# A change to a kernel

A Trainium2 kernel in raw Bass. Each change is traced through the code before it is run; then its result is given, and at the end why.

## The inputs

From the reference program:

~~~python
D_MODEL = 1024
BATCH = 1
SEQ = 1024
DEPTH = 1
GRID_W = 64
CTX_LEN = 256
EPS = 1e-6
CONV_CH = 256
CONV_WIDTH = 31
GDN_HEADS = 4
GDN_DK = 64
GDN_DV = 64
GDN_WIDTH = GDN_HEADS * GDN_DV
GDN_QKV = 2 * GDN_HEADS * GDN_DK + GDN_WIDTH
SHORT_CONV = 5
GDN_CHUNK = 64
HEAD_DIM = 64
ATTN_Q_HEADS = 8
ATTN_KV_HEADS = 2
ATTN_GROUP = ATTN_Q_HEADS // ATTN_KV_HEADS
ATTN_WIDTH = ATTN_Q_HEADS * HEAD_DIM
Q_BLOCK = 128
ROPE_THETA = 10000.0
MIX_WIDTH = CONV_CH + GDN_WIDTH + ATTN_WIDTH
N_GROUPS = 4
EXPERTS_PER_GROUP = 8
N_EXPERTS = N_GROUPS * EXPERTS_PER_GROUP
TOP_K = 2
D_EXPERT = 512
MOE_BLOCK = 128
IN_SIZES = (GDN_QKV, 2 * GDN_HEADS, 2 * GDN_HEADS,
            ATTN_KV_HEADS * HEAD_DIM, ATTN_KV_HEADS * HEAD_DIM,
            CONV_CH, CONV_CH, GDN_WIDTH, ATTN_WIDTH)
CTX_STATE_COLS = GDN_QKV + 4 * GDN_HEADS + 2 * ATTN_KV_HEADS * HEAD_DIM
D_IN = CTX_STATE_COLS + 2 * CONV_CH + GDN_WIDTH + ATTN_WIDTH
kernel_name = "hybrid_conv_deltanet_gqa_hmoe_dit"
~~~

The reference program's inputs, by name, type and shape:

~~~text
x: float32 [1, 1024, 1024]
c: float32 [1, 1024]
ctx: float32 [1, 256, 1024]
c_ctx: float32 [1024]
mod_w: float32 [1, 1024, 6144]
mod_b: float32 [1, 6144]
norm1_g: float32 [1, 1024]
norm2_g: float32 [1, 1024]
w_in: float32 [1, 1024, 2320]
conv_dw_w: float32 [1, 31, 256]
conv_dw_b: float32 [1, 256]
conv_ln_g: float32 [1, 256]
conv_ln_b: float32 [1, 256]
conv_pw_w: float32 [1, 256, 256]
conv_pw_b: float32 [1, 256]
gdn_conv_w: float32 [1, 5, 768]
gdn_a_log: float32 [1, 2, 4]
gdn_dt_bias: float32 [1, 2, 4]
gdn_norm_g: float32 [1, 64]
attn_q_norm_g: float32 [1, 64]
attn_k_norm_g: float32 [1, 64]
w_out: float32 [1, 1024, 1024]
router_group_w: float32 [1, 1024, 4]
router_group_b: float32 [1, 4]
router_expert_w: float32 [1, 1024, 32]
router_expert_b: float32 [1, 32]
expert_w_gate: float32 [1, 32, 1024, 512]
expert_w_up: float32 [1, 32, 1024, 512]
expert_w_down: float32 [1, 32, 512, 1024]
final_norm_g: float32 [1024]
~~~

## The kernel

This version passes the check below. Parts that the changes do not touch are left out, as marked.

~~~python
from contextlib import ExitStack
import concourse.bass as bass
from concourse import mybir
F32 = mybir.dt.float32
F32R = mybir.dt.float32r
I32 = mybir.dt.int32
U32 = mybir.dt.uint32
ALU = mybir.AluOpType
ACT = mybir.ActivationFunctionType
AX = mybir.AxisListType
P = 128
D = 1024
KT = D // P
L, LC = 1024, 256
NT, NCT = L // P, LC // P
TA = NT + NCT
TOK = L + LC
# ... lines 18 to 42 left out
def constants():
# ... lines 44 to 46 left out
    earlier = p < f
# ... lines 48 to 51 left out
    places = [np.repeat(np.resize(np.asarray(v), P)[:, None], P, axis=1) for v in rank_tables()]
    cst = np.concatenate([np.asarray(m, np.float32) for m in wide_masks + narrow + places], axis=1)
    row = np.repeat(np.arange(L // 64), 64).astype(np.float32)
    col = (np.arange(L) % 64).astype(np.float32)
    inv = (10000.0 ** (-np.arange(16, dtype=np.float32) / 16)).astype(np.float32)
    ang = np.stack([row[:, None] * inv, col[:, None] * inv], axis=1)
    cos = np.cos(ang).astype(np.float32)
    sin = np.sin(ang).astype(np.float32)
    ctab = np.stack([cos, cos], axis=2).reshape(L, 64)
    stab = np.stack([-sin, sin], axis=2).reshape(L, 64)
    rope = np.concatenate([ctab, stab], axis=1).astype(np.float32)
# ... lines 63 to 66 left out
def trunk(nc, x, c, ctx_in, c_ctx, mod_w, mod_b, norm1_g, norm2_g, w_in,
# ... lines 68 to 72 left out
    with ctx:
        live = []
        def sem(name):
            live.append(nc.alloc_semaphore(name))
            return live[-1]
# ... lines 78 to 85 left out
        psum = ctx.enter_context(nc.psum_tensor("psum", [P, 8, 512], F32))
        def at(kb, *dims, dt=F32):
            n = 1
            for d in dims:
                n *= d
            o = int(kb * 256)
            v = arena[:, o:o + n] if o < CUT else small[:, o - CUT:o - CUT + n]
            if dt != F32:
                v = v.bitcast(dt)
            if len(dims) == 2:
                v = v.rearrange("p (a b) -> p a b", a=dims[0])
            elif len(dims) == 3:
                v = v.rearrange("p (a b c) -> p a b c", a=dims[0], b=dims[1])
            elif len(dims) == 4:
                v = v.rearrange("p (a b c d) -> p a b c d", a=dims[0], b=dims[1], c=dims[2])
            return v
# ... lines 102 to 122 left out
        cvg = at(186.25, 2, L + CW - 1)
# ... lines 124 to 135 left out
        ropet, cacc, kn = at(149, NT, P), at(131, 2, L), at(51, TA, KVH, HD)
# ... lines 137 to 145 left out
        NX = 19 + NE + 5
        xn_dram = nc.dram_tensor("normed_rows", (L, D), F32).ap()
        y_dram = nc.dram_tensor("expert_out", (NX * P, D), F32).ap()
        gate_dram = nc.dram_tensor("gate_rows", (2, D), F32).ap()
        s_small, s_id = sem("s_small"), sem("s_id")
        s_x = [sem(f"s_x{i}") for i in range(TA)]
        s_w12, s_w12b, s_wkv, s_w3, s_modb = sem("s_w12"), sem("s_w12b"), sem("s_wkv"), sem("s_w3"), sem("s_modb")
        s_ring = [sem(f"s_ring{i}") for i in range(3)]
        s_pads, s_cs = sem("s_pads"), sem("s_cs")
        s_slice, s_modrow, s_cols, s_colv = sem("s_slice"), sem("s_modrow"), sem("s_cols"), sem("s_colv")
        s_gates = sem("s_gates")
        s_modA, s_modD, s_modC, s_row2 = sem("s_modA"), sem("s_modD"), sem("s_modC"), sem("s_row2")
        s_ssq, s_std, s_rstd, s_xn = sem("s_ssq"), sem("s_std"), sem("s_rstd"), sem("s_xn")
        s_pj, s_pja, s_pjd = sem("s_pj"), sem("s_pja"), sem("s_pjd")
        s_tap, s_tapt, s_tapv, s_col, s_gain, s_rope = (sem("s_" + n) for n in ("tap", "tapt", "tapv", "col", "gain", "rope"))
        s_pad2, s_sc, s_silu, s_conv = (sem("s_" + n) for n in ("pad2", "sc", "silu", "conv"))
        s_kv, s_ssk, s_stdk, s_kn = (sem("s_" + n) for n in ("kv", "ssk", "stdk", "kn"))
        s_sqp, s_ssq2, s_std2, s_rec, s_vq, s_pq = (sem("s_" + n) for n in ("sqp", "ssq2", "std2", "rec", "vq", "pq"))
        s_ones, s_mean, s_xc, s_sqc, s_var, s_lstd, s_lrec, s_ln, s_hc = (
            sem("s_" + n) for n in ("ones", "mean", "xc", "sqc", "var", "lstd", "lrec", "ln", "hc"))
        qn = qtok.rearrange("p t (h d) -> p t h d", d=HD)
        idr = at_r("ident_r", 88, P)
        attnT, convT = at(17, 4, L), at(33, 2, L)
# ... lines 169 to 179 left out
        s2_kt, s2_ktv, s2_ktl, s2_zo, s2_zk, s2_zero, s2_idr = (
            sem("s2_" + n) for n in ("kt", "ktv", "ktl", "zo", "zk", "zero", "idr"))
        s2_t, s2_qt, s2_a, s2_nm, s2_row, s2_rowv = (sem("s2_" + n) for n in ("t", "qt", "a", "nm", "row", "rowv"))
        s2_hi, s2_qs, s2_hi2, s2_qs2 = sem("s2_hi"), sem("s2_qs"), sem("s2_hi2"), sem("s2_qs2")
        s2_zrow, s2_fill, s2_pw = sem("s2_zrow"), sem("s2_fill"), sem("s2_pw")
        s2_st, s2_exp, s2_pv, s2_first, s2_add, s2_den, s2_rec, s2_o = (
            sem("s2_" + n) for n in ("st", "exp", "pv", "first", "add", "den", "rec", "o"))
        s2_part = sem("s2_part")
        s2_pwm, s2_out, s2_ev = sem("s2_pwm"), sem("s2_out"), sem("s2_ev")
# ... lines 189 to 220 left out
        def evac_jobs(eng, me, n0, n1):
            for n in range(n0, n1):
# ... lines 223 to 228 left out
                if kind == "xT":
                    a0, na = GROUPS[i]
                    dst, src = hT[:, j, a0 * P:(a0 + na) * P], b[:, 0:na * P]
                    if e == "A":
                        nc.scalar.activation(dst, src, ACT.Copy).then_inc(done, 1)
# ... lines 234 to 250 left out
                elif kind == "kv":
                    nc.scalar.activation(ab[:, i, :], b[:, 0:16], ACT.Copy)
# ... lines 253 to 261 left out
                if e == "A":
                    nc.scalar.activation(dst, src, ACT.Copy).then_inc(done, 1)
# ... lines 264 to 296 left out
        def conformer_step():
# ... lines 298 to 303 left out
            if j == 0:
                nc.vector.wait_ge(s_pjd, evacuated(27 + 4 * m, "D"))
                ins = nc.vector.tensor_scalar(cacc[:, m, :], cvg[:, m, 0:L], dwT[:, m, 0:1], ccol[:, 0, m:m + 1],
                                              ALU.mult, ALU.add)
            else:
                ins = nc.vector.scalar_tensor_tensor(cacc[:, m, :], cvg[:, m, j:j + L], dwT[:, m, j:j + 1],
# ... lines 310 to 333 left out
        def queries(act, n):
# ... lines 335 to 337 left out
            nc.scalar.activation(qT2[n % 4], psum[:, MISC, :], ACT.Copy).then_inc(s2_qt, 1)
# ... lines 339 to 363 left out
        def row_out(act, n):
# ... lines 365 to 367 left out
            nc.scalar.activation(qTm[n % 4], psum[:, MISC, :], ACT.Copy).then_inc(s2_rowv, 1)
# ... lines 369 to 422 left out
        def _(pool):
# ... lines 424 to 434 left out
            for v in (cvg[:, :, 0:15], cvg[:, :, 15 + L:30 + L]):
# ... lines 436 to 471 left out
        def _(act):
# ... lines 473 to 494 left out
            for j in range(2, 4):
                last = nc.scalar.activation(modrow[0:2, j * 512:(j + 1) * 512], psum[32 * j:32 * j + 2, 0, :], ACT.Copy)
# ... lines 497 to 509 left out
            nc.scalar.activation(idr, ident, ACT.Copy).then_inc(s2_idr, 1)
            act.wait_ge(s_ssk, 1)
            nc.scalar.activation(ssh[:, 64:84], ssh[:, 64:84], ACT.Sqrt, bias=eps_h[:, 0:1], scale=1.0 / HD).then_inc(s_stdk, 1)
            def keys_out(g0):
                for g in range(g0, g0 + 3):
# ... lines 515 to 517 left out
                    nc.scalar.activation(kTh[:, v, o:o + w], psum[:, g % 3, 0:w], ACT.Copy).then_inc(s2_ktv, 1)
# ... lines 519 to 837 left out
        def _(sp):
            sp.dma_start(wpw, conv_pw_w.rearrange("a (k p) n -> p (a k) n", p=P)).then_inc(s2_pw, 16)
            sp.wait_ge(s2_zrow, 1)
            sp.dma_start(y_dram.rearrange("(p b) (a n) -> p (b a) n", p=P, n=256),
                         zrow.unsqueeze(1).broadcast_to([P, NX * D // 256, 256])).then_inc(s2_fill, 16)
# ... lines 843 to 903 left out
        def _(act):
# ... lines 905 to 915 left out
            def raw_out(p):
                hh, m = divmod(p, QH // 2)
                act.wait_ge(s2_pv, KTL * (p + 1))
                nc.scalar.activation(attnT[:, m, hh * 512:(hh + 1) * 512], psum[:, 7, :], ACT.Copy).then_inc(s2_ev, 1)
# ... lines 920 to 1068 left out
        gdnT = at(57, 2, L)
# ... lines 1070 to 1081 left out
        early_dram = nc.dram_tensor("early_out", (2, L, 512), F32).ap()
# ... lines 1083 to 1089 left out
        def sems(names):
            return (sem("s3_" + n) for n in names.split())
# ... lines 1092 to 1097 left out
        s3_dlow, s3_dinc, s3_G, s3_Q, s3_L, s3_PT = sems("dlow dinc G Q L PT")
        s3_low = [sem("s3_low0"), sem("s3_low1")]
        s3_sys, s3_base, s3_back, s3_inv = ([sem(f"s3_{n}{g}") for g in range(2)] for n in ("sys", "base", "back", "inv"))
# ... lines 1101 to 1103 left out
        s3_esp, s3_est = ([sem(f"s3_{n}{i}") for i in range(2)] for n in ("esp", "est"))
# ... lines 1105 to 1129 left out
        def inverse_in(eng, g, n):
            s0, ns = SLOTS[g]
            v = (XT_all, X_all)[n]
            for m in range(8):
                rows = bass.AP(inv_h, ((n * 8 + m) * TA + 2 * s0) * 8 * 256, [[16, 16], [256, 16 * ns], [1, 16]])
# ... lines 1135 to 1138 left out
        def _(sp):
# ... lines 1140 to 1147 left out
            def collect(t):
                g = group(t)
                sp.wait_ge(s3_low[t % 2], 16 * (t // 2 + 1))
                for n in range(8):
                    q0 = t % 2 * 64 + n * 8
                    diagonal = bass.AP(low_h, t * P * 512 + n * 16 * 512 + n % 4 * 16, [[64, 8], [512, 16], [1, 16]])
# ... lines 1154 to 1276 left out
        def _(act):
            link = [0]
            def chain(ins):
                link[0] += 1
                bump(act, s3_a, ins, link[0])
            def tokens(t):
                act.wait_ge(s3_tr, 2 * t + 1)
                nc.scalar.activation(tok[:, t, 0:2].rearrange("p a h d -> p (a h d)"), psum[:, 2 * t % 4, :], ACT.Copy
# ... lines 1285 to 1300 left out
            nc.scalar.activation(v[:, :, 0], v[:, :, 0], ACT.Sqrt, bias=e2[:, 1:2], scale=float(HD))
            nc.scalar.activation(v[:, :, 1], v[:, :, 1], ACT.Sqrt, bias=e2[:, 0:1], scale=1.0).then_inc(s3_stdn, 1)
            def transposed(t):
# ... lines 1304 to 1309 left out
                nc.scalar.activation(kqT[:, t % 2, 0:na], psum[:, 0, 0:na * P].rearrange("p (a n) -> p a n", a=na), ACT.Copy)
                nc.scalar.activation(kbT[:, t % 2], psum[:, 1, :].rearrange("p (a n) -> p a n", a=4), ACT.Copy
# ... lines 1312 to 1317 left out
            def early_sums(e):
# ... lines 1319 to 1322 left out
                nc.scalar.activation(early_y(e), psum[:, EARLY_BANK[e], :], ACT.Copy).then_inc(s3_ey, 1)
# ... lines 1324 to 1336 left out
            for t in range(1, TA):
# ... lines 1338 to 1341 left out
                if t <= 5:
                    zeros = ident[:, 0:HD].unsqueeze(1).unsqueeze(1).broadcast_to([P, 2, 8, HD])
                    nc.scalar.activation(XT_all[:, 2 * t - 2:2 * t], zeros, ACT.Copy, scale=0.0).then_inc(s3_clear, 1)
# ... lines 1345 to 1363 left out
            def merged(t, level):
                act.wait_ge(s3_WT, 2 * t + 1 + level)
                for c_ in range(2):
                    last = nc.scalar.activation(WT_[half(c_), t % 2], bank(4 * (t % 2) + c_)[half(c_)], ACT.Copy)
                last.then_inc(s3_WTv, 1)
            def corner(t):
                act.wait_ge(s3_R32, t + 1)
                for c_ in range(2):
                    r = slice(64 * c_ + 32, 64 * c_ + 64)
                    last = nc.scalar.activation(X_all[r, t, 4:8, 0:32], bank(4 * (t % 2) + 2 + c_)[r, 4:8, 0:32], ACT.Copy)
                last.then_inc(s3_T1, 1)
            def outputs(t):
# ... lines 1376 to 1379 left out
                for c_ in range(2):
                    last = nc.scalar.activation(wT_all[:, t, :, half(c_)], bank(b0 + c_)[:, 0:4], ACT.Copy)
                last.then_inc(s3_wv, 1)
                if lat(t):
                    act.wait_ge(s3_u, t + 1)
                    for i in range(2):
                        last = nc.scalar.activation(qgT_all[:, t - NCT, 2 * i:2 * i + 2],
                                                    psum[:, b0 + i, 256:512].rearrange("p (h n) -> p h n", h=2), ACT.Copy)
# ... lines 1388 to 1398 left out
            def chain(ins):
                link[0] += 1
                bump(dve, s3_v, ins, link[0])
# ... lines 1402 to 1535 left out
        def _(pe):
# ... lines 1537 to 1653 left out
            def blocks(b, t, lhs, rhs, which=range(8)):
                for a in which:
# ... lines 1656 to 1744 left out
        xn = [at(4 * t if t < 4 else 25 + 4 * t, D) for t in range(NT)]
        fourth = ExitStack()
        b4 = fourth.enter_context(nc.Block())
        def sems4(names):
            return (sem("s4_" + n) for n in names.split())
# ... lines 1750 to 1753 left out
        s4_ssq, s4_rms, s4_rrms, s4_xn, s4_early0, s4_early1 = sems4("ssq rms rrms xn early0 early1")
# ... lines 1755 to 1793 left out
        def _(act):
            for i in range(4, STEPS):
                for d in range(2):
# ... lines 1797 to 1802 left out
                    nc.scalar.activation(o1s[r, i % 2].rearrange("p h n -> p (h n)"), psum[r, 4 + d, 0:256], ACT.Copy
# ... lines 1804 to 1806 left out
            for n in range(4):
                m, hh = divmod(n, 2)
                act.wait_ge(s4_yt, n + 1)
                nc.scalar.activation(gdnT[:, m, hh * 512:(hh + 1) * 512], psum[:, n, :], ACT.Copy).then_inc(s4_yv, 1)
# ... lines 1811 to 1820 left out
        def _(dve):
            link = [0]
            def chain(ins):
                link[0] += 1
                bump(dve, s4_v, ins, link[0])
# ... lines 1826 to 1871 left out
            def normalise(t):
# ... lines 1873 to 1877 left out
                nc.vector.tensor_scalar(xn[t], x1[:, t], rstd[:, t:t + 1], None, ALU.mult).then_inc(s4_xn, 1)
# ... lines 1879 to 1956 left out
            for n in range(4):
                m, hh = divmod(n, 2)
                for t in range(4):
                    last = nc.tensor.transpose(psum[:, n, t * P:(t + 1) * P],
                                               otok[:, hh * 4 + t, 2 * m:2 * m + 2].rearrange("p h n -> p (h n)"), ident)
                last.then_inc(s4_yt, 1)
            pe.wait_ge(s4_yv, 4)
            for n in range(2 * NT):
                if n >= 4:
                    pe.wait_ge(s4_ev, n - 3)
                    sums(n)
                project(n, late_k).then_inc(s4_mm, 1)
        fourth.close()
        retire_semaphores()
        STEPS6 = [BLOCKS6[b] for b in ORDER6]
        NS = len(STEPS6)
        LOOP_ROW = LOOP_BLOCK * P
        assert sorted(ORDER6) + [LOOP_BLOCK] == list(range(len(BLOCKS6)))
        owner6, final6 = {}, {}
        for s in range(NS):
            for h, (_, _, r) in enumerate(STEPS6[s]):
                owner6.setdefault(r, (s, h))
                final6[r] = s
        loop_rank = BLOCKS6[LOOP_BLOCK][0][2]
        def first_row(s):
            return ORDER6[s] * P
        h2T = at(101, 2, KT, 512)
        wr = at(97, KT, NG + NE)
        lgT = at(98.5, 2, 512)
        lg = at(162, NT, NG + NE)
        gpad, gmax = at(164, NT, 8), at(164.25, NT, 8)
        gidx, gidf = at(164.5, NT, 8, dt=U32), at(164.75, NT, 1)
        gexp, gsum = at(165, NT, NG), at(165.25, NT)
        inG, le = at(166, NT, NE), at(167, NT, NE)
        m1, i1 = at(168, NT, 8), at(168.25, NT, 8, dt=U32)
        m2, i2 = at(168.5, NT, 8), at(168.75, NT, 8, dt=U32)
        sel1, sel2, selS = at(169, NT, NE), at(170, NT, NE), at(171, NT, NE)
        before = at(172, NE, NT + 1)
        chosen, go_on = at(57, NE, NT + 1), at(58.5, NE, NT + 1)
        pos, late = at(174, NT, NE), at(175, NT, NE)
        more = at(176, NE, 8)
        cnt, key, over, nbs, bend, bst, zer = (at(177 + .125 * i, NE) for i in range(7))
        base_cap, diff, ranked = at(178, 2, NE), at(178.25, NE), at(178.375, NE)
        base, cap = base_cap[:, 0], base_cap[:, 1]
        gt, gt2, onehot = (at(179 + .125 * i, NE) for i in range(3))
        keyc, rkc, exf = at(179.5, 1), at(179.53125, 1), at(179.625, NE + 1)
        ended = at(57, NE, NE)
        blkf = at(184, NE)
        slf1, slf2 = at(184.75, NT), at(184.875, NT)
        e_row, g_row, j_row, b_row = at(186, NE), at(186.25, NE), at(186.5, 8), at(186.75, NE)
        rev_row, rev_col, e_col = at(187, NE), at(187.25, 1), at(187.3125, 1)
        rbias = at(188, NG + NE)
        early, ones5 = at(190, P), at(190.5, P)
        places = at(180, 2, P)
        i1f, i2f, e2, wsum = at(191.5, NT, 1), at(191.625, NT, 1), at(191.75, NT), at(191.875, NT)
        w1, w2 = at(202.5, NT), at(202.625, NT)
        slot1, slot2 = at(202.75, NT, dt=I32), at(202.875, NT, dt=I32)
        exs, loop_e, loop_n = at(203, NE, dt=I32), at(203.25, NE + 1, dt=I32), at(203.5, 1, dt=I32)
        NB = NX
        table, loop_rows, loop_mark = at(193, NB, dt=I32), at(193.5, 1, dt=I32), at(193.75, NE + 3)
        loop_zero = at(193.53125, 1, dt=I32)
        loop_y = at(193.5625, NE + 1, dt=I32)
        row_hot, blk, above = at(32, 2, NT, P), at(41, 2, NT, 2, NB), at(60.75, 2, NT, NB + 1)
        blk_id, blk_w = blk[:, :, :, 0], blk[:, :, :, 1]
        NL = NB - LOOP_ROW // P
# ... lines 2022 to 2027 stand in the diff
            return (sem("s5_" + n) for n in names.split())
        s5_wr, s5_early, s5_iota, s5_rows, s5_ex, s5_loop = sems5("wr early iota rows ex loop")
        s5_v, s5_t, s5_ta, s5_td = sems5("v t ta td")
# ... lines 2031 to 2044 stand in the diff
        done6 = {"G": s6_G, "U": s6_U, "D": s6_D}
        from6 = {"G": gw, "U": uw, "D": dw}
        order6 = []
        for s in range(NS + 1):
            for kind, u in (("G", s), ("U", s), ("D", s - 1)):
                if 0 <= u < NS:
                    order6 += [(kind, r) for h, (_, _, r) in enumerate(STEPS6[u]) if owner6[r] == (u, h)]
        order6.pop()
        def released(piece):
            kind, r = piece
            return 3 * final6[r] + {"G": 0, "U": 1, "D": 5}[kind]
        place6, held = {}, [None] * NR
        for piece in order6:
            slot = held.index(None) if None in held else min(range(NR), key=lambda i: released(held[i]))
            before_ = held[slot]
            place6[piece] = slot, (place6[before_][1] if before_ else 0) + 1, before_
            held[slot] = piece
        last_rank, next_rank = STEPS6[NS - 1][0][2], STEPS6[NS - 2][0][2]
        LOOP_SLOT = {kind: place6[kind, r][:2] for kind, r in (("G", last_rank), ("U", last_rank), ("D", next_rank))}
        assert all(held[slot] == (kind, last_rank if kind != "D" else next_rank) for kind, (slot, _) in LOOP_SLOT.items())
        final_slot = min((i for i in range(NR) if i not in [slot for slot, _ in LOOP_SLOT.values()]),
                         key=lambda i: released(held[i]))
        LAST_SLOT = final_slot, place6[held[final_slot]][1] + 1, held[final_slot]
        def expert_in(sp, kind, r):
            slot, n, before_ = place6[kind, r]
            ex = sp.value_load(exs[0:1, r:r + 1], min_val=0, max_val=NE - 1)
            if before_:
                sp.wait_ge(done6[before_[0]], final6[before_[1]] + 1)
            sp.dma_start(ring6[slot], from6[kind][:, bass.ds(ex, 1)].rearrange("p e f -> p (e f)")).then_inc(s6_w[slot], 16)
        EARLY6 = 5
        @b5.sync
        def _(sp):
            sp.dma_start(wr[:, :, 0:NG], router_group_w.rearrange("a (p k) n -> p (a k) n", p=P)).then_inc(s5_wr, 16)
            sp.dma_start(wr[:, :, NG:], router_expert_w.rearrange("a (p k) n -> p (a k) n", p=P)).then_inc(s5_wr, 16)
            sp.dma_start(rbias[:, 0:NG], drow(router_group_b)).then_inc(s5_wr, 16)
            sp.dma_start(rbias[:, NG:], drow(router_expert_b)).then_inc(s5_wr, 16)
            sp.dma_start(early, cst[:, M_EARLY * P:(M_EARLY + 1) * P]).then_inc(s5_early, 16)
            sp.dma_start(places, cst[:, M_PLACES:M_PLACES + 2 * P].rearrange("p (a n) -> p a n", a=2)).then_inc(s5_early, 16)
            for t in range(NT):
                sp.dma_start(xn_dram[t * P:(t + 1) * P, :], xn[t]).then_inc(s5_xn, 16)
            sp.wait_ge(s5_ex, 1)
            sp.wait_ge(s5_l, 2)
            for kind, r in order6[:EARLY6]:
                expert_in(sp, kind, r)
        @b5.gpsimd
        def _(pool):
            e = nc.gpsimd
            e.memset(zer, 0.0)
            e.memset(chosen[:, :, 0:1], 0.0)
            e.memset(go_on[:, :, 0:1], 0.0)
            e.memset(go_on[:, :, 1:], 1.0)
            e.memset(ones5, 1.0)
            e.memset(loop_zero, 0)
            e.memset(gpad, NEG)
            f = dict(allow_small_or_imprecise_dtypes=True)
            e.iota(e_row, [[1, NE]], base=0, channel_multiplier=0, **f)
            e.iota(g_row, [[1, NG], [0, EPG]], base=0, channel_multiplier=0, **f)
            e.iota(j_row, [[P, 8]], base=0, channel_multiplier=0, **f)
            e.iota(b_row, [[1, NE]], base=0, channel_multiplier=0, **f)
            e.iota(rev_row, [[-1, NE]], base=NE - 1, channel_multiplier=0, **f)
            e.iota(rev_col, [[0, 1]], base=NE - 1, channel_multiplier=-1, **f)
            e.iota(blk_edge, [[P, NB + 1]], base=0, channel_multiplier=0, **f)
            e.iota(lane_row, [[1, P]], base=0, channel_multiplier=0, **f)
            e.iota(tok_col, [[P, NT]], base=0, channel_multiplier=1, **f)
            e.iota(e_col, [[0, 1]], base=0, channel_multiplier=1, **f).then_inc(s5_iota, 1)
            e.iota(loop_y, [[1, NE + 1]], base=LOOP_ROW // P - 1, channel_multiplier=0, **f).then_inc(s5_iota, 1)
            pool.wait_ge(s5_iota, 2)
            e.iota(loop_y[:, 0:1], [[0, 1]], base=first_row(NS - 1) // P, channel_multiplier=0, **f).then_inc(s5_iota, 1)
        @b5.scalar
        def _(act):
            for n in range(2 * KT):
                hh, k = divmod(n, KT)
                if k % 2 == 0:
                    act.wait_ge(s5_t, n + 1)
                    nc.scalar.activation(h2T[:, hh, k], psum[:, n % 4, :], ACT.Identity, bias=colB2[:, k:k + 1],
                                         scale=colA2[:, k:k + 1]).then_inc(s5_ta, 1)
            act.wait_ge(s5_lt, 1)
            nc.scalar.activation(lgT[0:NG + NE, 0], psum[0:NG + NE, 4, :], ACT.Copy).then_inc(s5_lta, 1)
            act.wait_ge(s5_le, 1)
            nc.scalar.activation(gexp, gexp, ACT.Exp).then_inc(s5_exp, 1)
# ... lines 2125 to 2132 stand in the diff
        @b5.vector
        def _(dve):
            e = nc.vector
            link = [0]
            def chain(ins):
                link[0] += 1
                bump(dve, s5_v, ins, link[0])
            for n in range(2 * KT):
                hh, k = divmod(n, KT)
                if k % 2:
                    dve.wait_ge(s5_t, n + 1)
                    e.tensor_scalar(h2T[:, hh, k], psum[:, n % 4, :], colA2[:, k:k + 1], colB2[:, k:k + 1],
                                    ALU.mult, ALU.add).then_inc(s5_td, 1)
            ne = NG + NE
            dve.wait_ge(s5_lt, 1)
            e.tensor_copy(lgT[64:64 + ne, 1], psum[64:64 + ne, 5, :]).then_inc(s5_ltd, 1)
            dve.wait_ge(s5_wr, 64)
            dve.wait_ge(s5_iota, 1)
            for hh in range(2):
                dve.wait_ge(s5_l, hh + 1)
                last = e.tensor_tensor(lg[:, 4 * hh:4 * hh + 4], psum[:, 6 - 3 * hh, 0:4 * ne].rearrange("p (t n) -> p t n", t=4),
                                       rbias.unsqueeze(1).broadcast_to([P, 4, ne]), ALU.add)
            chain(last)
            chain(e.tensor_copy(gpad[:, :, 0:NG], lg[:, :, 0:NG]))
            for t in range(NT):
                last = e.max(gmax[:, t], gpad[:, t])
            chain(last)
            for t in range(NT):
                last = e.max_index(gidx[:, t], gmax[:, t], gpad[:, t])
            last.then_inc(s5_ord, 1)
            e.tensor_tensor(gexp, lg[:, :, 0:NG], gmax[:, :, 0:1].broadcast_to([P, NT, NG]), ALU.subtract
                            ).then_inc(s5_le, 1)
            dve.wait_ge(s5_ord, 1)
            chain(e.tensor_copy(gidf, gidx[:, :, 0:1]))
            grow = g_row.unsqueeze(1).broadcast_to([P, NT, NE])
            erow = e_row.unsqueeze(1).broadcast_to([P, NT, NE])
            chain(e.tensor_tensor(inG, grow, gidf.broadcast_to([P, NT, NE]), ALU.is_equal))
            chain(e.tensor_scalar(inG, inG, -NEG, NEG, ALU.mult, ALU.add))
            chain(e.tensor_tensor(le, lg[:, :, NG:], inG, ALU.add))
            for m, i, f_, sel in ((m1, i1, i1f, sel1), (m2, i2, i2f, sel2)):
                for t in range(NT):
                    last = e.max(m[:, t], le[:, t])
                chain(last)
                for t in range(NT):
                    last = e.max_index(i[:, t], m[:, t], le[:, t])
                chain(last)
                chain(e.tensor_copy(f_, i[:, :, 0:1]))
                chain(e.tensor_tensor(sel, erow, f_.broadcast_to([P, NT, NE]), ALU.is_equal))
                if sel is sel1:
                    chain(e.scalar_tensor_tensor(le, sel, NEG, le, ALU.mult, ALU.add))
            m1v, m2v = m1[:, :, 0], m2[:, :, 0]
            e.tensor_tensor(e2, m2v, m1v, ALU.subtract).then_inc(s5_le, 1)
            chain(e.tensor_tensor(selS, sel1, sel2, ALU.add))
            chain(e.tensor_copy(chosen[:, :, 1:], selS.rearrange("p t n -> p n t")))
            e.tensor_tensor_scan(before.rearrange("p n t -> p (n t)"), go_on.rearrange("p n t -> p (n t)"),
                                 chosen.rearrange("p n t -> p (n t)"), 0.0, ALU.mult, ALU.add).then_inc(s5_sel, 1)
            dve.wait_ge(s5_exp, 1)
            chain(e.tensor_reduce(gsum, gexp, AX.X, ALU.add))
            dve.wait_ge(s5_e2, 1)
            chain(e.tensor_scalar(wsum, e2, 1.0, None, ALU.add))
            chain(e.tensor_tensor(wsum, wsum, gsum, ALU.mult))
            chain(e.reciprocal(w1, wsum))
            chain(e.tensor_tensor(w2, w1, e2, ALU.mult))
            dve.wait_ge(s5_rank, 1)
            e.tensor_copy(cnt, psum[:, 7, 256:256 + NE])
            e.scalar_tensor_tensor(key, psum[:, 7, 256:256 + NE], float(NE), rev_row, ALU.mult, ALU.add)
            chain(e.scalar_tensor_tensor(keyc[0:NE], psum[0:NE, 7, 288:289], float(NE), rev_col[0:NE], ALU.mult, ALU.add))
            e.tensor_scalar(gt[0:NE], key[0:NE], keyc[0:NE, 0:1], None, ALU.is_lt).then_inc(s5_gt, 1)
            chain(e.tensor_scalar(gt2[0:NE], key[0:NE], keyc[0:NE, 0:1], None, ALU.is_gt))
            chain(e.tensor_reduce(rkc[0:NE], gt2[0:NE], AX.X, ALU.add))
            e.tensor_scalar(onehot[0:NE], e_row[0:NE], rkc[0:NE, 0:1], None, ALU.is_equal).then_inc(s5_hot, 1)
            dve.wait_ge(s5_rk, 1)
            e.tensor_scalar(ranked[0:NE], psum[0:NE, 6, 0:NE], e_col[0:NE, 0:1], None, ALU.is_equal).then_inc(s5_ranked, 1)
            dve.wait_ge(s5_exf, 1)
            e.tensor_copy(exf[0:1, 0:NE], psum[0:1, 5, 0:NE])
            e.tensor_copy(exs[0:1], psum[0:1, 5, 0:NE]).then_inc(s5_ex, 1)
            dve.wait_ge(s5_place, 1)
            chain(e.tensor_copy(base_cap, psum[:, 6, 64:64 + 2 * NE].rearrange("p (a n) -> p a n", a=2)))
            chain(e.tensor_tensor(over, cnt, cap, ALU.subtract))
            chain(e.tensor_tensor(more, over.unsqueeze(2).broadcast_to([P, NE, 8]),
                                  j_row.unsqueeze(1).broadcast_to([P, NE, 8]), ALU.is_gt))
            chain(e.tensor_reduce(nbs, more, AX.X, ALU.add))
            chain(e.tensor_tensor_scan(bend, nbs, zer, 0.0, ALU.add, ALU.add))
            chain(e.tensor_tensor(bst, bend, nbs, ALU.subtract))
            chain(e.scalar_tensor_tensor(diff, bst, float(P), cap, ALU.mult, ALU.subtract))
            chain(e.scalar_tensor_tensor(diff, diff, float(LOOP_ROW + P), base, ALU.add, ALU.subtract))
            def wide(row):
                return row.unsqueeze(1).broadcast_to([P, NT, NE])
            ranks = psum[:, 7, 0:NT * NE].rearrange("p (t n) -> p t n", t=NT)
            chain(e.tensor_tensor(late, ranks, wide(cap), ALU.is_ge))
            chain(e.tensor_tensor(late, late, wide(diff), ALU.mult))
            chain(e.tensor_tensor(pos, ranks, wide(base), ALU.add))
            chain(e.tensor_tensor(pos, pos, late, ALU.add))
            for sel, sf, slot in ((sel1, slf1, slot1), (sel2, slf2, slot2)):
                chain(e.tensor_tensor(sel, sel, pos, ALU.mult))
                chain(e.tensor_reduce(sf, sel, AX.X, ALU.add))
                e.tensor_copy(slot, sf).then_inc(s5_slot, 1)
            dve.wait_ge(s5_xn, 16 * NT)
            for n, (sf, w) in enumerate(((slf1, w1), (slf2, w2))):
                at_slot = sf.unsqueeze(2)
                chain(e.tensor_tensor(above[:, n], at_slot.broadcast_to([P, NT, NB + 1]),
                                      blk_edge.unsqueeze(1).broadcast_to([P, NT, NB + 1]), ALU.is_ge))
                e.tensor_tensor(blk_w[:, n], above[:, n, :, 0:NB], above[:, n, :, 1:NB + 1], ALU.subtract)
                chain(e.tensor_reduce(blk_no[:, n], above[:, n], AX.X, ALU.add))
                chain(e.tensor_scalar(blk_no[:, n], blk_no[:, n], -float(P), float(P), ALU.mult, ALU.add))
                chain(e.tensor_tensor(lane[:, n], sf, blk_no[:, n], ALU.add))
                e.tensor_tensor(blk_id[:, n], blk_w[:, n], tok_col.broadcast_to([P, NT, NB]), ALU.mult)
                chain(e.tensor_tensor(blk_w[:, n], blk_w[:, n], w.unsqueeze(2).broadcast_to([P, NT, NB]), ALU.mult))
                e.tensor_tensor(row_hot[:, n], lane[:, n].unsqueeze(2).broadcast_to([P, NT, P]),
                                lane_row.unsqueeze(1).broadcast_to([P, NT, P]), ALU.is_equal).then_inc(s5_lane, 1)
            dve.wait_ge(s5_lane, 2)
            chain(e.tensor_tensor(ended[0:1], bend[0:1].unsqueeze(1).broadcast_to([1, NE, NE]),
                                  b_row[0:1].unsqueeze(2).broadcast_to([1, NE, NE]), ALU.is_le))
            chain(e.tensor_reduce(blkf[0:1], ended[0:1], AX.X, ALU.add))
            chain(e.tensor_scalar(blkf[0:1], blkf[0:1], float(NE - 1), None, ALU.min))
            e.tensor_copy(loop_e[0:1, 2:], blkf[0:1, 0:NE - 1])
# ... lines 2249 to 2254 stand in the diff
                hh, k = divmod(n, KT)
                if n >= 4:
                    if n % 2 == 0:
                        pe.wait_ge(s5_ta, n // 2 - 1)
                    else:
                        pe.wait_ge(s5_td, n // 2 - 1)
                for t in range(4):
                    last = nc.tensor.transpose(psum[:, n % 4, t * P:(t + 1) * P],
                                               xn[4 * hh + t][:, k::KT], ident)
                last.then_inc(s5_t, 1)
            pe.wait_ge(s5_wr, 64)
            ne = NG + NE
            pe.wait_ge(s5_ta, KT)
            pe.wait_ge(s5_td, KT)
            for k in range(KT):
                for hh in range(2):
                    last = nc.tensor.matmul(psum[64 * hh:64 * hh + ne, 4 + hh, :], wr[:, k], h2T[:, hh, k],
                                            start=k == 0, stop=k == KT - 1)
            last.then_inc(s5_lt, 1)
            for hh, copied in enumerate((s5_lta, s5_ltd)):
                pe.wait_ge(copied, 1)
                r = slice(64 * hh, 64 * hh + ne)
                for t in range(4):
                    last = nc.tensor.matmul(psum[:, 6 - 3 * hh, t * ne:(t + 1) * ne], lgT[r, hh, t * P:(t + 1) * P], ident[r, r],
                                            start=True, stop=True)
                last.then_inc(s5_l, 1)
            pe.wait_ge(s5_sel, 1)
            pe.wait_ge(s5_early, 32)
            pe.wait_ge(s5_iota, 1)
            nc.tensor.matmul(psum[:, 7, 256:256 + NE], ones5, before[:, :, NT], start=True, stop=True)
            nc.tensor.matmul(psum[0:NE, 7, 288:289], before[:, :, NT], ones5[:, 0:1], start=True, stop=True)
            nc.tensor.matmul(psum[:, 7, 0:NT * NE], early, selS.rearrange("p t n -> p (t n)"), start=True, stop=False)
            nc.tensor.matmul(psum[:, 7, 0:NT * NE], ones5, before[:, :, 0:NT].rearrange("p n t -> p t n"),
                             start=False, stop=True).then_inc(s5_rank, 1)
            pe.wait_ge(s5_gt, 1)
            nc.tensor.matmul(psum[:, 6, 0:NE], ones5[0:NE], gt[0:NE], start=True, stop=True).then_inc(s5_rk, 1)
            pe.wait_ge(s5_hot, 1)
            nc.tensor.matmul(psum[0:1, 5, 0:NE], e_col[0:NE], onehot[0:NE], start=True, stop=True).then_inc(s5_exf, 1)
            pe.wait_ge(s5_ranked, 1)
            for n in range(2):
                last = nc.tensor.matmul(psum[:, 6, 64 + n * NE:64 + (n + 1) * NE], places[0:NE, n], ranked[0:NE], start=True, stop=True)
            last.then_inc(s5_place, 1)
            for n in range(2):
                pe.wait_ge(s5_lane, n + 1)
                for t in range(NT):
                    last = nc.tensor.matmul(psum[:, 4, 0:2 * NB], row_hot[:, n, t], blk[:, n, t].rearrange("p a b -> p (a b)"),
                                            start=n + t == 0, stop=n * NT + t == 2 * NT - 1)
            last.then_inc(s5_tab, 1)
        fifth.close()
        xg = at(177, D)
        xT = at(181, KT, P)
        hid, hT = at(185, FE), at(189, FT, P)
        ye = at(194.5, D)
        gate2 = at(187, 512), at(191, 512)
        sixth = ExitStack()
        b6 = sixth.enter_context(nc.Block())
        def sems6(names):
            return (sem("s6_" + n) for n in names.split())
        s6_X, s6_xA, s6_xD, s6_sg, s6_h, s6_H, s6_hT, s6_yD, s6_yst, s6_g2 = sems6("X xA xD sg h H hT yD yst g2")
        y1, y2 = at(0, NT, D), at(32, NT, D)
        gainF = at(101, D)
        sq7 = at(113, D)
        yo = at(117, NT, D)
        POOL_SUMS = (5, 6)
        PE_SUMS = {0: 0, 2: 2, 4: 6}
        LAST7 = (1, 0, 3, 2, 5, 4, 7, 6)
        def x2(t):
            if t in PE_SUMS:
                return psum[:, PE_SUMS[t]:PE_SUMS[t] + 2, :].rearrange("p a n -> p (a n)")
            return x1[:, t]
        rows_mark, stores_mark = at(194, 1), at(194.125, 1)
        s7_y = [sem(f"s7_y{t}") for t in range(NT)]
        s7_row, s7_sum, s7_pair, s7_pe, s7_x2, s7_ssq, s7_std, s7_rstd, s7_out, s7_st = (
            sem("s7_" + n) for n in "row sum pair pe x2 ssq std rstd out st".split())
        def trips(eng):
            return eng.value_load(loop_n[0:1, 0:1], min_val=1, max_val=NE)
        def row_block(rows, b):
            if isinstance(b, int):
                return rows[b * P:(b + 1) * P, :]
            return rows.rearrange("(b p) n -> b p n", p=P)[bass.ds(b, 1)].rearrange("b p n -> (b p) n")
        def rows_of(s):
            return ORDER6[s] if isinstance(s, int) and s < NS else s + (LOOP_ROW // P - NS)
        @b6.sync
        def _(sp):
            sp.wait_ge(s5_loop, 1)
            for kind, r in order6[EARLY6:]:
                expert_in(sp, kind, r)
            n = trips(sp)
            def loop_in(kind, i, at_):
                slot = LOOP_SLOT[kind][0]
                ex = sp.value_load(loop_e[0:1, bass.ds(at_, 1)], min_val=0, max_val=NE - 1)
                sp.wait_ge(done6[kind], i + (NS if kind != "D" else NS - 1))
                sp.dma_start(ring6[slot], from6[kind][:, bass.ds(ex, 1)].rearrange("p e f -> p (e f)")
                             ).then_inc(s6_w[slot], 16)
            with sp.Fori(0, n) as i:
                loop_in("G", i, i + 1)
                loop_in("U", i, i + 1)
                loop_in("D", i, i)
            ex = sp.value_load(loop_e[0:1, bass.ds(n, 1)], min_val=0, max_val=NE - 1)
            slot, _, before_ = LAST_SLOT
            sp.wait_ge(done6[before_[0]], final6[before_[1]] + 1)
            sp.dma_start(ring6[slot], dw[:, bass.ds(ex, 1)].rearrange("p e f -> p (e f)")).then_inc(s6_w[slot], 16)
            sp.wait_ge(s6_D, n + NS)
            sp.dma_start(gainF, final_norm_g.partition_broadcast(P)).then_inc(s7_row, 16)
            for n, t in enumerate(LAST7):
                sp.wait_ge(s7_out, n + 1)
                sp.dma_start(out[0, t * P:(t + 1) * P, :], yo[:, t]).then_inc(s7_st, 16)
            sp.wait_ge(s7_st, 16 * NT)
        @b6.gpsimd
        def _(pool):
            def rows_in(s):
                b = rows_of(s)
                if isinstance(b, int):
                    which = table[:, b:b + 1]
                else:
                    which = loop_rows
                    col = table[:, bass.ds(b, 1)]
# ... lines 2372 to 2380 stand in the diff
                pool.wait_ge(s6_X, s)
                rows_in(s)
            n = trips(pool)
            with pool.Fori(0, n) as i:
                pool.wait_ge(s6_X, i + (NS + 1))
                rows_in(i + (NS + 1))
            pool.wait_ge(s6_xg, (n + (NS + 1)) * 16)
            nc.gpsimd.tensor_tensor(rows_mark, epst, epst, ALU.add)
            pool.wait_ge(s6_yst, (n + NS) * 16)
            nc.gpsimd.tensor_tensor(stores_mark, epst, epst, ALU.add)
            for t in range(NT):
                for dst, slot in ((y1, slot1), (y2, slot2)):
                    nc.gpsimd.indirect_dma_start(dst[:, t], None, y_dram[:, :],
                                                 bass.IndirectOffsetOnAxis(ap=slot[:, t:t + 1], axis=0)).then_inc(s7_y[t], 16)
            for i, t in enumerate(POOL_SUMS):
                pool.wait_ge(s7_y[t], 32)
                nc.gpsimd.tensor_tensor(y1[:, t], y1[:, t], y2[:, t], ALU.add).then_inc(s7_pair, 1)
        @b6.scalar
        def _(act):
            def tokens(s):
                act.wait_ge(s6_X, s + 1)
                for k in range(4):
                    last = nc.scalar.activation(xT[:, k], psum[:, 2, k * P:(k + 1) * P], ACT.Identity,
                                                bias=colB2[:, k:k + 1], scale=colA2[:, k:k + 1])
                last.then_inc(s6_xA, 1)
            def gate(s):
                act.wait_ge(s6_G, s + 1)
                nc.scalar.activation(hid, psum[:, 0, :], ACT.Silu).then_inc(s6_sg, 1)
            def hidden(s):
                act.wait_ge(s6_H, s + 1)
                nc.scalar.activation(hT, psum[:, 6, :].rearrange("p (k n) -> p k n", k=FT), ACT.Copy).then_inc(s6_hT, 1)
            def result(s):
                act.wait_ge(s6_yD, s + 1)
                if isinstance(s, int):
                    b = first_row(s) // P
                else:
                    b = act.value_load(loop_y[0:1, bass.ds(s - (NS - 1), 1)], min_val=0, max_val=NX - 1)
                act.dma_start(row_block(y_dram, b), ye).then_inc(s6_yst, 16)
            def step(s):
                gate(s)
                tokens(s + 1)
                if not isinstance(s, int) or s:
                    result(s - 1)
                hidden(s)
            for hh in range(2):
                act.dma_start(gate2[hh], drow(gate_dram[1:2, 512 * hh:512 * hh + 512])).then_inc(s6_g2, 16)
            tokens(0)
            for s in range(NS):
                step(s)
            n = trips(act)
            with act.Fori(0, n) as i:
                step(i + NS)
            result(n + (NS - 1))
            adds = [t for t in LAST7 if t not in PE_SUMS]
            for n, t in enumerate(LAST7):
                if t in PE_SUMS:
                    act.wait_ge(s7_pe, list(PE_SUMS).index(t) + 1)
                else:
                    act.wait_ge(s7_x2, adds.index(t) + 1)
                if n:
                    act.wait_ge(s7_ssq, n)
                nc.scalar.activation(sq7, x2(t), ACT.Square, accum_out=ssq[:, t:t + 1]).then_inc(s7_ssq, 1)
                act.wait_ge(s7_ssq, n + 1)
                nc.scalar.activation(rstd[:, t:t + 1], ssq[:, t:t + 1], ACT.Sqrt, bias=epst, scale=1.0 / D).then_inc(s7_std, 1)
        @b6.vector
        def _(dve):
            dve.wait_ge(s5_table, 2)
# ... lines 2448 to 2458 left out
            def result(s, stored):
# ... lines 2460 to 2462 left out
                if isinstance(s, int):
                    w = wtab[:, first_row(s) // P:first_row(s) // P + 1]
                else:
                    w = loop_w[:, bass.ds(s - (NS - 1), 1)]
# ... lines 2467 to 2505 left out
        def _(pe):
            def tokens(s):
                pe.wait_ge(s6_xg, (s + 1) * 16)
                for k in range(KT):
                    last = nc.tensor.transpose(psum[:, 2 + k // 4, (k % 4) * P:(k % 4 + 1) * P], xg[:, k::KT], ident)
# ... lines 2511 to 2596 left out
def kernel(**inputs):
# ... lines 2598 to 2607 left out
    out = nc.dram_tensor("out", (1, L, D), F32, kind="ExternalOutput").ap()
# ... lines 2609 to 2611 left out
~~~

## The check

Each version is built for the chip and then run in the instruction-level simulator with its race detector on. The run must end, and the outputs must be finite and agree with the reference within bounds. A version can fail by a data race, a semaphore race, a deadlock, NaN or inf, wrong values, a read of memory that it has not written, or a refusal by the build. The simulator fills memory that was never written with NaN and refuses most reads of bytes that still belong to an earlier tile.

## Change 1, to the kernel above

~~~diff
--- before.py
+++ after.py
@@ -2022,6 +2022,7 @@
         wtab, loop_w = at(198.5, NB), at(198.75, NL + 1)
         blk_edge, lane_row, tok_col = at(184.25, NB + 1), at(181, P), at(185, NT, 1)
         blk_no, lane = at(185.125, 2, NT), at(185.25, 2, NT)
+        no_row = at(186, NB)
         fifth = ExitStack()
         b5 = fifth.enter_context(nc.Block())
         def sems5(names):
@@ -2031,14 +2032,14 @@
         s5_lt, s5_lta, s5_ltd, s5_l, s5_le, s5_exp, s5_e2 = sems5("lt lta ltd l le exp e2")
         s5_sel, s5_rank, s5_slot, s5_ord = sems5("sel rank slot ord")
         s5_gt, s5_rk, s5_hot, s5_exf, s5_ranked, s5_place = sems5("gt rk hot exf ranked place")
-        s5_xn, s5_lane, s5_tab, s5_table = sems5("xn lane tab table")
+        s5_xn, s5_lane, s5_tab, s5_table, s5_idx = sems5("xn lane tab table idx")
         FT = FE // P
         RING_KB = (16, 97, 113, 129, 145, 0, 32, 48, 161)
         NR = len(RING_KB)
         ring6 = [at(kb, 4096) for kb in RING_KB]
         s6_w = [sem(f"s6_w{i}") for i in range(NR)]
         s6_G, s6_U, s6_D = sem("s6_G"), sem("s6_U"), sem("s6_D")
-        s6_xg, s6_col = sem("s6_xg"), sem("s6_col")
+        s6_xg, s6_col, s6_clear = sem("s6_xg"), sem("s6_col"), sem("s6_clear")
         gw = expert_w_gate.rearrange("a e (p k) f -> p (a e) (k f)", p=P)
         uw = expert_w_up.rearrange("a e (p k) f -> p (a e) (k f)", p=P)
         dw = expert_w_down.rearrange("a e (p k) f -> p (a e) (k f)", p=P)
@@ -2125,8 +2126,7 @@
             act.wait_ge(s5_le, 2)
             nc.scalar.activation(e2, e2, ACT.Exp).then_inc(s5_e2, 1)
             act.wait_ge(s5_tab, 1)
-            nc.scalar.activation(table, psum[:, 4, 0:NB], ACT.Copy).then_inc(s5_table, 1)
-            nc.scalar.activation(wtab, psum[:, 4, NB:2 * NB], ACT.Copy)
+            nc.scalar.activation(wtab, psum[:, 4, NB:2 * NB], ACT.Copy).then_inc(s5_table, 1)
             nc.scalar.activation(loop_w[:, 1:], psum[:, 4, 2 * NB - NL:2 * NB], ACT.Copy)
             b = NB + first_row(NS - 1) // P
             nc.scalar.activation(loop_w[:, 0:1], psum[:, 4, b:b + 1], ACT.Copy).then_inc(s5_table, 1)
@@ -2249,6 +2249,9 @@
             e.tensor_copy(loop_e[0:1, 0:1], exf[0:1, last_rank:last_rank + 1])
             e.tensor_copy(loop_e[0:1, 1:2], exf[0:1, loop_rank:loop_rank + 1])
             e.tensor_scalar(loop_n[0:1], bend[0:1, NE - 1:NE], 1.0, None, ALU.add).then_inc(s5_loop, 1)
+            dve.wait_ge(s5_tab, 1)
+            chain(e.tensor_scalar(no_row, psum[:, 4, NB:2 * NB], 0.0, float(4 * NX * P), ALU.is_equal, ALU.mult))
+            e.tensor_tensor(table, no_row, psum[:, 4, 0:NB], ALU.add).then_inc(s5_idx, 1)
         @b5.tensor
         def _(pe):
             for n in range(2 * KT):
@@ -2372,9 +2375,13 @@
                     nc.gpsimd.tensor_tensor(loop_rows, col, loop_zero, ALU.add).then_inc(s6_col, 1)
                     pool.wait_ge(s6_col, s - NS)
                     nc.gpsimd.tensor_tensor(loop_mark[:, bass.ds(s - NS, 1)], epst, epst, ALU.add)
-                nc.gpsimd.indirect_dma_start(xg, None, xn_dram[:, :], bass.IndirectOffsetOnAxis(ap=which, axis=0)
-                                             ).then_inc(s6_xg, 16)
+                nc.gpsimd.indirect_dma_start(xg, None, xn_dram[:, :], bass.IndirectOffsetOnAxis(ap=which, axis=0),
+                                             bounds_check=L - 1, oob_is_err=False).then_inc(s6_xg, 16)
+            pool.wait_ge(s5_loop, 1)
             pool.wait_ge(s5_table, 1)
+            pool.wait_ge(s5_idx, 1)
+            nc.gpsimd.memset(xg, 0.0).then_inc(s6_clear, 1)
+            pool.wait_ge(s6_clear, 1)
             pool.wait_ge(s5_xn, 16 * NT)
             rows_in(0)
             for s in range(1, NS + 1):
~~~

### Trace

1. The diff, hunk by hunk.
 - `no_row = at(186, NB)`: a new SBUF view.
 - Two new semaphores, `s5_idx` and `s6_clear`.
 - ScalarE loses the `table` copy from PSUM bank 4. The `wtab` copy now carries the first `s5_table` increment.
 - VectorE gains `dve.wait_ge(s5_tab, 1)`, a `tensor_scalar` from bank 4 into `no_row`, and a `tensor_tensor` from `no_row` and bank 4 into `table`.
 - The Pool gather gains `bounds_check=L - 1, oob_is_err=False`. Ahead of the first gather stand waits on `s5_loop` and `s5_idx`, a `memset` of `xg`, and a wait on `s6_clear`.

2. Space of `no_row`. NB = NX = 19+32+5 = 56. The view takes 224 bytes from 186 KiB, so it ends at 186.21875. `g_row` begins at 186.25 and is untouched. `e_row` (186 to 186.125) is overlaid. Does any read of `e_row` remain? Its last printed reader is the VectorE instruction writing `onehot`, which increments `s5_hot`. PE waits on that and increments `s5_exf`, and VectorE does `dve.wait_ge(s5_exf, 1)` long before `no_row` is written. The `iota` write precedes `dve.wait_ge(s5_iota, 1)`. This overlay closes.

3. The later owner of those bytes is `hid = at(185, FE)`, from 185 to 187. ScalarE writes it after `s6_G`. That follows PE's matmuls, which follow the first gather, which follows `pool.wait_ge(s5_idx, 1)`. `s5_idx` comes from the last reader of `no_row`. Closed.

4. Values. `blk_w` holds exact zeros for a block to which a token does not belong, and `row_hot` is zero for other lanes, so an empty row's column in bank 4 is exactly 0. `is_equal` gives 1, and times 4*56*128 gives 28672. The id sum there is 0, so `table` holds 28672, above L-1 = 1023. For a used row, `no_row` is 0 and `table` is the token id, 0 to 1023, exact in fp32. If `e2` underflows, the weight is 0 and the skipped row is multiplied by 0; the output is unchanged.

5. Operands. The `tensor_tensor` has one SBUF input and one PSUM input; the Trainium skill allows VectorE at most one tensor input from PSUM. The output is int32 in SBUF, as with the older `tensor_copy(slot, sf)`. The same-engine read of `no_row` is covered by `chain(...)`, which calls `bump(dve, s5_v, ins, link[0])`; the body of `bump` is left out, and its name and count argument match increment and wait.

6. `s5_table` count. Before, `table` gave 1 and `loop_w[:, 0:1]` gave 2. Now `wtab` gives 1 and `loop_w` gives 2. `dve.wait_ge(s5_table, 2)` is still met. Pool's read of `table` has moved to VectorE's product, and `pool.wait_ge(s5_idx, 1)` covers it. Later reads of `table` in the loop are on Pool, after the same wait.

7. The `memset` of `xg`. `xg` spans 177 to 181, over `cnt`, `bend`, `base_cap`, `exf` and `places`. Who reads these last? VectorE reads `exf` and `bend` for `loop_e` and `loop_n`, ending in `s5_loop`. PE reads `places` before `s5_place`, on which VectorE has waited. Pool waits for `s5_loop` and `s5_idx`, so the memset is after them. The gather follows `pool.wait_ge(s6_clear, 1)`. Closed.

8. Skipped rows. At s = 0 a skipped row of `xg` keeps the 0.0 of the memset. At s = 1 it keeps step 0's row; in the loop trips it keeps an older one. All are finite. `pool.wait_ge(s6_X, s)` orders each refill after the transposes. The row's weight is 0 in `wtab` or `loop_w`, so the product is 0, and no `slot1` or `slot2` names an empty row. The completion still counts 16 per gather in `s6_xg`, as far as the printed lines show.

9. Loop path. `loop_rows` is `col + loop_zero`; 28672 + 0 is exact. Its bound applies the same way.

10. Deadlock. VectorE's new wait needs `s5_tab`, which PE gives after `s5_lane` reaches 2. VectorE has issued both `s5_lane` increments before the new wait. Pool's waits on `s5_loop` and `s5_idx` are on increments made unconditionally in block five, and its wait on `s6_clear` is on its own `memset`. No cycle.

11. PSUM bank 4 after `s5_tab`. ScalarE does `act.wait_ge(s5_tab, 1)` and then three reads: `psum[:, 4, NB:2 * NB]`, `psum[:, 4, 2 * NB - NL:2 * NB]` and `psum[:, 4, b:b + 1]`. VectorE now does `dve.wait_ge(s5_tab, 1)` and then two reads: `psum[:, 4, NB:2 * NB]` and `psum[:, 4, 0:NB]`. All cover 128 partitions, hence all four quadrants. Is either engine held behind the other? VectorE waits on no `s5_table` between them; that wait stands in the next block. ScalarE waits on no `s5_idx`. One PE increment frees both, so their reads can run together.

12. Does reading alone matter? The Trainium skill's page on PSUM says that any two different engines on one bank and quadrant at once raise `PSUM_COLLISION`, ScalarE read with VectorE read included, and that the readers mostly get wrong data. The bank is not arbitrated. It also says that disjoint columns of the bank do not help.

13. How the printed code treats such pairs. At `s5_lt`, ScalarE reads bank 4 and VectorE bank 5. During the transposes, even n goes to ScalarE and odd n to VectorE, in different banks. The old version kept every bank-4 read after `s5_tab` in block five on ScalarE. The change is the first printed place in block five where two engines share a bank with no semaphore between them. Whether the detector counts two reads as a conflict is not settled by a printed line; that leaves real doubt.

14. Later use of bank 4. PE's first work in block six follows `s6_xg`, hence `s5_idx`, so VectorE's reads precede it. No second hazard there.

15. Weighing. Addresses, counts, values and waits close. The riskiest access is VectorE's read of bank 4 beside ScalarE's, both released by `s5_tab` with nothing ordering them. The forecast is a PSUM bank conflict, reported as a race, with a substantial chance of a pass if unordered reads are not counted.

Verdict before the run: it fails with a data race (chance of passing: 46 in 100).

### Result

The version failed with a data race.

~~~text
PsumBankConflict: PSUM bank conflict (core 0): Activation READ(psum) and the earlier DVE READ(psum) both use PSUM bank 4, partitions 0-31, and nothing orders them: the earlier instruction is DVE instruction #894 and engine Activation is only synchronized with DVE instructions through #886.
Prior Instruction I-9770 : DVE TensorScalarPtr wait:S[s5_tab]>=1 out=[dt.float32@arena_set+47616:[[49788, 128], [1, 56]]] in=[dt.float32@psum_set+2104:[[4096, 128], [1, 56]], 0, 28672] op0=AluOpType.is_equal reverse0=False op1=AluOpType.mult reverse1=False apply_transpose=False is_tensor_scalar_addr=False is_scalar_tensor_tensor=False is_tensor_tensor_scan=False negate_second_output=False  update:S[s5_v]++1
Current Instruction I-9557 : ACT Activation wait:S[s5_tab]>=1 out=[dt.float32@small_set+1028:[[3212, 128], [1, 56]]] in=[dt.float32@psum_set+2104:[[4096, 128], [1, 56]], 0, 1, 0] func=ActivationFunctionType.Copy  update:S[s5_table]++1
~~~

## Trying a fix

Step 11 found it. The message pairs VectorE #894, bank 4 into `no_row` (47616 is 186 KiB), with ScalarE's `wtab` copy; both read psum_set+2104 and wait only for `s5_tab`. ScalarE is synchronized with VectorE only through #886. VectorE must start after ScalarE's last bank-4 read.

~~~diff
--- before.py
+++ after.py
@@ -2250,5 +2250,5 @@
             e.tensor_copy(loop_e[0:1, 1:2], exf[0:1, loop_rank:loop_rank + 1])
             e.tensor_scalar(loop_n[0:1], bend[0:1, NE - 1:NE], 1.0, None, ALU.add).then_inc(s5_loop, 1)
-            dve.wait_ge(s5_tab, 1)
+            dve.wait_ge(s5_table, 2)
             chain(e.tensor_scalar(no_row, psum[:, 4, NB:2 * NB], 0.0, float(4 * NX * P), ALU.is_equal, ALU.mult))
             e.tensor_tensor(table, no_row, psum[:, 4, 0:NB], ALU.add).then_inc(s5_idx, 1)
~~~

`s5_table` reaches 2 only with ScalarE's third and last read of bank 4, so both VectorE reads follow all three, and PE's writes through ScalarE's wait on `s5_tab`. ScalarE needs nothing that VectorE gives after this wait, so no cycle arises, and the count of 2 is unchanged. The remaining risk is a fault hidden so far: the skipped rows of the bounded gather or the reused bytes under `no_row` and `xg`. Chance of passing: 88 in 100.

The patched version passed the check.

The pass confirms that starting VectorE's reads after `s5_table` reaches 2 clears the conflict and that no other fault was hidden behind it in this check; the patched version was not run on a chip. The patch cures the fault and keeps the whole change. It gives up only the overlap of VectorE's two bank 4 reads with ScalarE's three. The try says that VectorE "must" start after ScalarE's last read of bank 4, which is too strong: the rule needs one order or the other. ScalarE could instead wait for `s5_idx` before its three reads, since VectorE needs nothing from them before it gives `s5_idx`.

## Why change 1 failed

The rule is the Trainium skill's page on PSUM, and the check enforces it: two engines may not access one bank and quadrant at once, reads against reads included. Before the change, every bank 4 read after `s5_tab` in block five stood on ScalarE, whose queue is strict FIFO, so no second engine read there. On a chip, overlapping reads raise `PSUM_COLLISION` and mostly return wrong data, so `wtab` or `table` could be corrupted.

The trace in hindsight. Steps 11 and 12 decided it and hold: the first found the unordered reads, the second the rule for read against read. The doubt in step 13, whether the detector counts two reads, is settled: it does. The arithmetic of step 4 holds too: the message prints the fill of 28672.

Step 5 leaned on `bump`, whose body is left out, and step 8 on the skipped gather rows being left unchanged. The pass of the patched version agrees with both, in the simulator only.

To carry over. When a change moves one of several PSUM reads to another engine, check that a semaphore orders it against the reads left behind in the same bank and quadrant, even when all of them only read and start from the same producer's increment.
